# A change to a kernel

A Trainium2 kernel in raw Bass. Each change is traced through the code before it is run; then its result is given, and at the end why.

## The inputs

From the reference program:

~~~python
D_MODEL = 1024
BATCH = 1
SEQ = 1024
DEPTH = 1
MLA_HEADS = 8
MLA_Q_RANK = 384
MLA_KV_RANK = 256
MLA_NOPE = 128
MLA_ROPE = 64
MLA_V = 128
MLA_WIDTH = MLA_HEADS * MLA_V
RET_HEADS = 4
RET_QK = 256
RET_V = 512
RET_WIDTH = RET_HEADS * RET_V
RET_CHUNK = 128
ATTN_BLOCK = 128
ROPE_THETA = 10000.0
EPS = 1e-6
IN_SIZES = (MLA_Q_RANK, MLA_KV_RANK, MLA_ROPE, MLA_WIDTH,
            RET_HEADS * RET_QK, RET_HEADS * RET_QK, RET_WIDTH, RET_WIDTH,
            D_MODEL, D_MODEL)
IN_TOTAL = 384 + 256 + 64 + 1024 + 1024 + 1024 + 2048 + 2048 + 1024 + 1024
kernel_name = "hybrid_mla_retention_gated_block"
_drawn_inputs = setup_inputs
def setup_inputs(seed: int = 0) -> dict:
    key = jax.random.key(seed)
    ks = jax.random.split(key, 17)
    f32 = jnp.float32
    def w(k, shape, fan_in):
        return jax.random.normal(k, shape, f32) * (fan_in ** -0.5)
    def gain(k, shape):
        return 1.0 + 0.02 * jax.random.normal(k, shape, f32)
    x = jax.random.normal(ks[0], (BATCH, SEQ, D_MODEL), f32)
    c = jax.random.normal(ks[1], (BATCH, D_MODEL), f32)
    positions = (jnp.arange(SEQ, dtype=jnp.int32)[None, :]
                 + jax.random.randint(ks[2], (BATCH, 1), 0, 1024, dtype=jnp.int32))
    return {
        "x": x,
        "c": c,
        "positions": positions,
        "w_ada": w(ks[3], (DEPTH, D_MODEL, 3 * D_MODEL), D_MODEL),
        "b_ada": 0.02 * jax.random.normal(ks[4], (DEPTH, 3 * D_MODEL), f32),
        "g_pre": gain(ks[5], (DEPTH, D_MODEL)),
        "w_in": w(ks[6], (DEPTH, D_MODEL, IN_TOTAL), D_MODEL),
        "g_q": gain(ks[7], (DEPTH, MLA_Q_RANK)),
        "w_q_up": w(ks[8], (DEPTH, MLA_Q_RANK, MLA_HEADS * (MLA_NOPE + MLA_ROPE)), MLA_Q_RANK),
        "g_kv": gain(ks[9], (DEPTH, MLA_KV_RANK)),
        "w_kv_up": w(ks[10], (DEPTH, MLA_KV_RANK, MLA_HEADS * (MLA_NOPE + MLA_V)), MLA_KV_RANK),
        "g_ret": gain(ks[11], (DEPTH, RET_WIDTH)),
        "w_proj_mla": w(ks[12], (DEPTH, MLA_WIDTH, D_MODEL), MLA_WIDTH),
        "w_proj_ret": w(ks[13], (DEPTH, RET_WIDTH, D_MODEL), RET_WIDTH),
        "w_out": w(ks[14], (DEPTH, D_MODEL, D_MODEL), D_MODEL),
        "g_final": gain(ks[15], (D_MODEL,)),
    }
def setup_inputs(seed=0):
    import zlib
    import numpy as np
    out = dict(_drawn_inputs(seed))
    spreads = {}
    factors = {'b_ada': 2.751, 'g_pre': 4.631, 'g_q': 8.0, 'g_kv': 8.0, 'g_ret': 8.0, 'g_final': 2.849}
    for name, (base, spread) in spreads.items():
        noise = np.random.default_rng([zlib.crc32(name.encode()), seed]).standard_normal(out[name].shape)
        drawn = base * np.exp(spread * noise) if base else spread * noise
        out[name] = __import__('jax').numpy.asarray(drawn.astype(out[name].dtype))
    for name, factor in factors.items():
        out[name] = (out[name] * factor).astype(out[name].dtype)
    return out
~~~

## The kernel

This version passes the check below. Parts that the changes do not touch are left out, as marked.

~~~python
from contextlib import ExitStack
import numpy as np
import concourse.bass as bass
from concourse import mybir
F32 = mybir.dt.float32
F32R = mybir.dt.float32r
I32 = mybir.dt.int32
ALU = mybir.AluOpType
ACT = mybir.ActivationFunctionType
AX = mybir.AxisListType
P = 128
S = 1024
D = 1024
KD = D // P
NT = S // P
HALF = 512
EPS = 1e-6
Q_RANK, KV_RANK, ROPE = 384, 256, 64
KQ, KKV = Q_RANK // P, KV_RANK // P
H_MLA, NOPE, V_MLA = 8, 128, 128
SCALE = float(NOPE + ROPE) ** -0.5
H_RET, RET_QK, RET_V = 4, 256, 512
# ... lines 23 to 33 left out
KB = 1024
# ... lines 35 to 49 left out
SEQ = [("l", K_PE)] + [("l", n) for n in range(K_PE)]
# ... lines 51 to 57 left out
R_V = len(SEQ)
V_GROUPS, V_PARTS = H_RET, KD // 2
SEQ += [("r", n) for n in range(V_GROUPS * V_PARTS)]
FILL_UNITS = V_GROUPS * NT
R_MERGE = len(SEQ)
# ... lines 63 to 68 left out
QUADS = KD // 2
# ... lines 70 to 76 left out
SUM_BANKS, OTHER_BANKS = (6, 7, 5, 3), (1, 2, 4, 0)
ON_OTHER = (1, 3, 4)
# ... lines 79 to 97 stand in the diff
FORMS, FORM_SLOTS = 7, 5
FORM_AT = (24, 16, 28, 20, 32)
SUMS = 4
# ... lines 101 to 106 left out
WEIGHED_ASIDE = (3, 0, 1, 1)
CHUNKS = [1, 1, 1, 1, 2, 2, 2, 2]
BEFORE = [sum(CHUNKS[:i]) for i in range(NT + 1)]
FILL_START = 42
# ... lines 111 to 114 left out
CHUNK_STEPS = H_RET * NT
class Layer:
    def __init__(self, nc, sem, a, t, d, out, pools):
        self.nc, self.a, self.t, self.d, self.out = nc, a, t, d, out
        self.ones_r = t["ones_r"]
        def at(name, offset, shape, dt=F32):
            return nc.alloc_sbuf_tensor_at(name, shape, dt, offset=BASE + offset)
# ... lines 122 to 185 left out
        self.y_ret = [z("y_ret_stage_%d" % n, kb, [P, 4, P]) for n, kb in enumerate((36, 38, 32, 34))]
# ... lines 187 to 189 left out
        self.ret_t = [place[:, n, :] for place in (self.merge_t, late_t) for n in range(2)]
# ... lines 191 to 196 left out
        for n, (hi, lo) in enumerate(places):
            self.y_hi.append(at("y_hi_%d" % n, hi, [P, S], F32R))
            self.y_lo.append(at("y_lo_%d" % n, lo, [P, S], F32R))
            self.y_raw.append(at("y_raw_%d" % n, lo, [P, S]))
        self.t_raw, self.t_hi, self.t_lo = [], [], []
# ... lines 202 to 210 stand in the diff
        self.fifth_out = z("fifth_products", 16, [P, QUADS, HALF])
        self.second_out = z("first_and_sixth_products", 32, [P, QUADS, HALF])
# ... lines 213 to 225 left out
        stage_at = small.next
# ... lines 227 to 239 left out
                        z("v_stage_3", 96, [P, 2, HALF], F32R)]
# ... lines 241 to 248 stand in the diff
        self.silu_c = small.sb("silu_c", [P, KD])
# ... lines 250 to 258 left out
    def semaphores(self, sem):
# ... lines 260 to 267 stand in the diff
        self.squared = sem("squared")
# ... lines 269 to 290 left out
        self.w_lo_ready = sem("w_lo_ready")
# ... lines 292 to 299 stand in the diff
        self.form_summed = sem("form_product_summed")
# ... lines 301 to 307 left out
        self.split_lo_ready = sem("split_lo_ready")
# ... lines 309 to 316 stand in the diff
        self.gate_step = sem("gate_step")
        self.v_hi_ready = sem("v_hi_ready")
        self.v_lo_ready = sem("v_lo_ready")
        self.v_stored = [sem("v_stored_%d" % n) for n in range(3)]
        self.qk_loaded = [sem("qk_loaded_%d_then_t_operand_loaded_%d" % (n, n)) for n in range(2)]
        self.v_loaded = sem("v_head_loaded")
        self.head_gate_loaded = [sem("head_gate_then_second_block_loaded_%d" % n) for n in range(2)]
# ... lines 324 to 330 stand in the diff
        self.pt_lo_ready = sem("pt_lo_ready")
        self.pv_done = sem("pv_done")
        self.y_done = sem("y_done")
        self.y_stored = [sem("y_stored_%d_then_t_operand_loaded_%d" % (n, 2 + n)) for n in range(2)]
# ... lines 335 to 353 left out
        self.stats_done = sem("stats_done")
# ... lines 355 to 369 stand in the diff
        self.w_sums = self.form_sums
        self.ret_summed = sem("ret_product_summed")
        self.copied = self.rot_made
        self.c_full = self.h_full_ready
# ... lines 374 to 379 left out
        self.merge_step = sem("merge_step")
        self.merge_added = sem("merge_added")
# ... lines 382 to 392 left out
    def counts(self):
        self.filled = self.set_filled = 0
        self.fill_plan, self.set_plan = [], []
        done = FILL_START
# ... lines 397 to 399 left out
        for n in range(CHUNK_STEPS):
            first, between, last = 12 * max(n - 3, 0), n - 7, 16 * (n - CHUNK_STEPS + 4)
# ... lines 402 to 407 left out
        self.done, self.free, self.splits, self.store_count = {}, {}, {}, [0, 0, 0]
# ... lines 409 to 474 left out
        place = self.v_part_hi[(r - R_V) % V_PARTS] if R_V <= r < R_MERGE else self.w_hi[:, r % RING, :]
        return place[:, 0:self.weight(r)[1]]
    def lo_place(self, r):
        place = self.v_part_lo[(r - R_V) % V_PARTS] if R_V <= r < R_MERGE else self.w_lo[:, r % RING, :]
# ... lines 479 to 504 left out
        group, part = divmod(r - R_V, V_PARTS)
# ... lines 506 to 526 left out
        product, quad = divmod(u, QUADS)
# ... lines 528 to 561 left out
    def fill_product(self, m):
# ... lines 563 to 568 left out
        if pair % 4 in (0, 3):
            part, m = divmod(m, 12)
            half, m = divmod(m, 6)
            return 2 * pair + half, 2 * part + m // 3, m % 3
        half, m = divmod(m, UNIT)
        return 2 * pair + half, m // 3, m % 3
    def fill_unit_end(self, unit):
        pair, half = divmod(unit, 2)
# ... lines 577 to 589 left out
    def v_slot(self, unit):
        return 2 if unit in (1, FILL_UNITS - 1) else unit % 2
# ... lines 592 to 608 left out
    def set_units(self, step):
        done = self.units_after(self.set_plan, step)
# ... lines 611 to 627 stand in the diff
    def ret_bank(self, u):
        product, quad = divmod(u, QUADS)
        return (OTHER_BANKS if product in ON_OTHER else SUM_BANKS)[quad]
    def ret_block(self, tensor, gated):
        product, quad = divmod(gated, QUADS)
# ... lines 633 to 640 stand in the diff
# ... lines 641 to 669 left out
        for half in range(2):
# ... lines 671 to 733 left out
        for slot in range(4):
# ... lines 735 to 752 left out
        is_k, part = divmod(tile, 2)
# ... lines 754 to 844 left out
    def load_t(self, sp, unit):
        z_set, part = divmod(unit, 2 * KD)
        tile, half = divmod(part, 2)
# ... lines 848 to 852 left out
    def sync_retention(self, sp):
        d = self.d
        units = 0
        for n in range(CHUNK_STEPS):
# ... lines 857 to 870 left out
            if n + 4 < CHUNK_STEPS:
# ... lines 872 to 942 stand in the diff
            return
        e = quad + (QUADS if product == 5 else 0)
        if e == 0:
            sp.wait_ge(self.yr_done, CHUNK_STEPS)
        elif e >= 2:
            before = QUADS * (1 if e < 6 else 5) + (e - 2) % QUADS
# ... lines 949 to 951 left out
    def load_set0(self, sp, k):
# ... lines 953 to 958 left out
        for half in range(2):
            sp.wait_ge(self.y_stored[half], 16 * 2 * (k + 1))
        sp.dma_start(self.y_raw[k][:, :], self.d["y_mla"][k]).then_inc(self.set_loaded[k], 16)
# ... lines 962 to 968 stand in the diff
            sp.wait_ge(self.merge_added, 2 * KD - 1 + gated)
        tile = (lambda n: self.d["act_t"][H_MLA + GATES + KD + n])
        sp.dma_start(self.ret_t[place].rearrange("p (a n) -> p a n", n=P), self.ret_block(tile, gated))\
            .then_inc(self.ret_t_loaded[place], 16)
    def load_out_weight(self, sp, k):
# ... lines 974 to 986 stand in the diff
# ... lines 987 to 999 left out
            if u == 13:
                for gated in range(2, T_PLACES):
# ... lines 1002 to 1008 stand in the diff
                sp.wait_ge(self.w_sums, W_SUMS_FROM + QUADS * len(SUMMED))
# ... lines 1010 to 1031 left out
        for done in self.out_stored:
# ... lines 1033 to 1037 left out
    def gpsimd(self, pool):
# ... lines 1039 to 1073 left out
        for n in range(2, CHUNK_STEPS):
            if n == 9:
                for unit in range(units, FILL_UNITS):
# ... lines 1077 to 1108 stand in the diff
        for product in SUMMED:
            for quad in range(QUADS):
# ... lines 1111 to 1113 left out
                if product in SECOND_BLOCK:
                    e = quad + (QUADS if product == 5 else 0)
                    pool.wait_ge(self.second_loaded[e % 2], SECOND_FROM + 16 * (e // 2 + 1))
                    second = self.w_second[:, e % 2, :]
# ... lines 1118 to 1121 left out
                else:
                    pool.wait_ge(self.w_lo_ready, R_RET + QUADS * (product - 1) + quad + 1)
                    first, other = (kept, raw) if product == 2 else (raw, kept)
# ... lines 1125 to 1305 left out
        for half in range(2):
# ... lines 1307 to 1313 left out
        elif n in (1, 2, 3, 6):
# ... lines 1315 to 1331 left out
        source = self.out_stage[out]
# ... lines 1333 to 1371 left out
        elif s in self.v_splits:
# ... lines 1373 to 1488 left out
    def split_set(self, act, k):
# ... lines 1490 to 1497 stand in the diff
        place = 4 * (product % 2) + g
        self.nc.vector.tensor_tensor(self.t_lo[place][:, :, :], self.t_raw[place][:, :, :],
                                     self.t_hi[place][:, :, :].bitcast(F32), ALU.subtract).then_inc(self.t_lo_ready, 1)
    def split_out_weight(self, act, k):
        act.wait_ge(self.set_loaded[k], 32)
        self.nc.scalar.activation(self.out_hi[k][:, :], self.out_raw[k][:, :], ACT.Copy).then_inc(self.out_hi_ready, 1)
# ... lines 1504 to 1509 stand in the diff
            act.wait_ge(self.ret_summed, u + 1)
            self.split_weight(act, R_RET + u + RING)
            if product < 3:
# ... lines 1513 to 1523 stand in the diff
            if u == GATE_ROW_AT + KD:
                act.wait_ge(self.gate_step, KD)
                nc.scalar.activation(self.gate_hi[:, :], self.gate[:, :], ACT.Copy).then_inc(self.gate_step, 1)
# ... lines 1527 to 1544 left out
        product, quad = divmod(u, QUADS)
# ... lines 1546 to 1553 left out
        product, quad = divmod(u, QUADS)
# ... lines 1555 to 1564 left out
    def whole_turns(self, dve, b):
# ... lines 1566 to 1568 left out
        done = 7 * (1 - b)
# ... lines 1570 to 1576 left out
    def reduced_angles(self, dve, b):
        nc = self.nc
        ang, turns = self.ang[b][:, :], self.turns[b][:, :]
        done = 7 * (1 - b)
        for i, part in enumerate((TURN_1, TURN_2, TURN_3)):
# ... lines 1582 to 1591 left out
    def rot_products(self, dve, r):
        kind, i = SEQ[r]
        first = kind == "a"
# ... lines 1595 to 1600 left out
        for part in range(2):
# ... lines 1602 to 1606 left out
        done = 0
# ... lines 1608 to 1772 left out
        bank = self.p[:, self.form_bank(pair, (2, 3, None, 4, 1)[n - 2]), :]
        done = SUMS + 5 * pair
        second, third, fourth = self.out_stage[1:]
# ... lines 1776 to 1863 left out
    def merge_unit(self, dve, unit):
        nc = self.nc
        tile, half = divmod(unit, 2)
        gate = self.merge_t[:, unit % 2, :]
# ... lines 1868 to 1870 left out
        nc.vector.scalar_tensor_tensor(out=out, in0=gate, scalar=1.0, in1=self.p[:, self.merge_bank(unit), :],
                                       op0=ALU.add, op1=ALU.mult).then_inc(self.merge_added, 1)
    def merge_bank(self, unit):
        return 1 + unit % 2
# ... lines 1875 to 1904 stand in the diff
        if n:
            dve.wait_ge(self.masked, 3 * n)
        first, second = (p[:, self.inner_bank(n), part * P:part * P + P] for part in range(2))
        nc.vector.tensor_tensor(self.inner[:, :], first, self.t["causal_kq"][:, :], ALU.mult).then_inc(self.masked, 1)
# ... lines 1909 to 1917 left out
    def vector_retention(self, dve):
        nc, p, t = self.nc, self.p, self.t
        units = 0
        for n in range(CHUNK_STEPS):
# ... lines 1922 to 1943 left out
            if m < NT - 1:
                for half in range(2):
                    dve.wait_ge(self.r_hi_ready, 2 * self.states_before(n) + half + 1)
                    nc.vector.tensor_tensor(self.r_lo[:, half, :], p[:, 6 + half, :], self.r_hi[:, half, :].bitcast(F32),
                                            ALU.subtract).then_inc(self.r_lo_ready, 1)
# ... lines 1949 to 1951 left out
# ... lines 1952 to 1962 stand in the diff
# ... lines 1963 to 1966 left out
            if n in MERGE_SPLIT:
                self.lower_weight(dve, R_MERGE + MERGE_SPLIT.index(n))
            for k in SET0_SPLIT.get(n, ()):
# ... lines 1970 to 1975 stand in the diff
    def lower_set(self, dve, k):
        dve.wait_ge(self.set_hi_ready, k + 1)
        self.nc.vector.tensor_tensor(self.y_lo[k][:, :], self.y_raw[k][:, :], self.y_hi[k][:, :].bitcast(F32),
                                     ALU.subtract).then_inc(self.set_lo_ready, 1)
    def lower_out_weight(self, dve, k):
        dve.wait_ge(self.out_hi_ready, k + 1)
        self.nc.vector.tensor_tensor(self.out_lo[k][:, :], self.out_raw[k][:, :], self.out_hi[k][:, :].bitcast(F32),
                                     ALU.subtract).then_inc(self.out_lo_ready, 1)
    def weigh_gate(self, dve, k):
# ... lines 1985 to 1992 stand in the diff
        dve.wait_ge(self.gate_step, k)
        nc.vector.scalar_tensor_tensor(out=self.gate[:, :], in0=self.gate_w[:, k % 2, :], scalar=self.silu_c[:, k:k + 1],
                                       in1=self.gate[:, :], op0=ALU.mult, op1=ALU.add).then_inc(self.gate_step, 1)
    def vector_output(self, dve):
        nc, p = self.nc, self.p
        for u in range(RET_UNITS):
# ... lines 1999 to 2006 left out
            elif u == GATE_ROW_AT + KD:
                dve.wait_ge(self.gate_step, KD + 1)
                nc.vector.tensor_tensor(self.gate_lo[:, :], self.gate[:, :], self.gate_hi[:, :].bitcast(F32), ALU.subtract)\
                    .then_inc(self.gate_step, 1)
# ... lines 2011 to 2017 stand in the diff
                dve.wait_ge(self.gate_step, KD + 4)
                nc.vector.tensor_scalar(self.gate[:, :], self.gate[:, :], 0.5, None, ALU.mult)\
# ... lines 2020 to 2182 left out
        even, odd = (slice(e, KD, 2) for e in range(2))
        low, high = slice(0, HALF), slice(HALF, S)
        sums = [(self.h_sum_hi[n], self.h_sum_lo[n]) for n in range(SUMS)]
# ... lines 2186 to 2219 left out
        i, slot = SEQ[r][1], r % RING
# ... lines 2221 to 2441 left out
    def ret_products(self, pe, u):
# ... lines 2443 to 2449 stand in the diff
                         (self.i_lo_ready, CHUNK_STEPS))[max(quad - 1, 0)])
# ... lines 2451 to 2468 stand in the diff
            last = self.nc.tensor.matmul(out, self.w_lo[:, slot, cut], x_hi, start=False, stop=k == KD - 1,
                                         skip_group_check=True)
        last.then_inc(self.ret_summed, 1)
    def tensor_merge(self, pe):
# ... lines 2473 to 2480 stand in the diff
                    last = self.nc.tensor.matmul(out, self.ones_r[:, :], self.gate_lo[:, cut], start=False, stop=True)
                last.then_inc(self.row_sums, 1)
            self.ret_products(pe, u)
    def tensor_output(self, pe):
        nc, p = self.nc, self.p
        def products(n, half, k):
# ... lines 2487 to 2490 left out
            nc.tensor.matmul(out, high, self.out_hi[k][:, cut], start=(k == 0), stop=False)
# ... lines 2492 to 2497 stand in the diff
            for n in range(2):
                for half in range(2):
                    last = products(n, half, k)
                    if k == KD - 1:
# ... lines 2502 to 2508 stand in the diff
                if n >= 4:
# ... lines 2510 to 2513 left out
def build(nc, a, out):
    with ExitStack() as ctx:
        def sem(name):
            return ctx.enter_context(nc.semaphore(name))
        def scratch(name, shape, dt=F32):
            return nc.dram_tensor(name, shape, dt, kind="Internal").ap()
        d = {
# ... lines 2521 to 2526 left out
            "qr_hl": scratch("qr_hl", (2, 2, P, 2, S)),
            "v_hl": scratch("v_hl", (H_MLA // 2, P, NT, 4 * V_MLA)),
# ... lines 2529 to 2535 stand in the diff
            "arena": arena,
# ... lines 2537 to 2559 left out
def shape_constants():
# ... lines 2561 to 2571 left out
    later = f[None, :] > f[:, None]
# ... lines 2573 to 2577 left out
def kernel(**inputs):
# ... lines 2579 to 2589 left out
    w_ret = inputs["w_proj_ret"][0]
# ... lines 2591 to 2602 left out
    arrays = {
# ... lines 2604 to 2613 left out
        .reshape(PAIRS, 2, P, KD // 2, 2, P).transpose(0, 2, 1, 4, 3, 5).reshape(PAIRS, P, 2, D),
# ... lines 2615 to 2621 stand in the diff
        "w_out": inputs["w_out"][0].reshape(KD, P, D),
# ... lines 2623 to 2635 left out
~~~

## The check

Each version is built for the chip and then run in the instruction-level simulator with its race detector on. The run must end, and the outputs must be finite and agree with the reference within bounds. A version can fail by a data race, a semaphore race, a deadlock, NaN or inf, wrong values, a read of memory that it has not written, or a refusal by the build. The simulator fills memory that was never written with NaN and refuses most reads of bytes that still belong to an earlier tile.

## Change 1, to the kernel above

~~~diff
--- before.py
+++ after.py
@@ -79,19 +79,20 @@
 GATED = (3, 4, 5, 6)
 T_PLACES = 4
 T_GROUPS = 4
-YR_FROM, HALF_FROM, HALF_STORED_FROM, SECOND_FROM = 16, 64, (208, 192), 64
-OPERAND_FROM, T_FROM, W_SUMS_FROM, COPIED_FROM = (384, 384, 256, 256), 5, 100, 8
-C_FULL_FROM, FOURTH_FROM, RET_T_FROM = KD, 64, (16 * KD, 16 * KD, 64, 64)
+YR_FROM, SECOND_FROM = 16, 64
+OPERAND_FROM, T_FROM, W_SUMS_FROM, COPIED_FROM = (384, 384, 256, 256, 64, 64, 64, 64), 5, 100, 8
+C_FULL_FROM, RET_T_FROM = KD, (16 * KD, 16 * KD, 64, 64)
+PAIR_CHUNKS = NT // 2
 GROUPS_SPLIT = ((0, 1), (2,), (3,), ())
 GATE_ROW_AT, GATE_ROW_UNIT = 4, 24
-OUT_SPLIT = {18: (0,), 23: (1,), 25: (2, 3), 26: (4, 5), 27: (6, 7)}
+OUT_SPLIT = {15: (0,), 23: (1,), 25: (2, 3), 26: (4, 5), 27: (6, 7)}
 OUT_ORDER = (1, 3, 5, 7, 0, 2, 4, 6)
 SEQ += [("s", u) for u in range(RET_UNITS)]
 R_END = len(SEQ)
 R_LAST_V = SEQ.index(("v", 3))
 OUT_BANKS = [(1, 2), (4, 0), (6, 7), (5, 3)]
-T_LOAD = {29: (0, 1), 30: (2, 3)}
-T_SPLIT = {30: (0, 1), 31: (2, 3)}
+T_LOAD = {29: (0, 1), 30: (2,)}
+T_SPLIT = {30: (0, 1), 31: (2,)}
 FILL_BANKS = (2, 1, 3)
 GATE_PAIRS = ACT_TILES // 2
 PAIRS = GATE_PAIRS + (4 * H_RET - RAW) // 2
@@ -202,9 +203,9 @@
         for slot in range(2):
             for g in range(T_GROUPS):
                 hi, lo = places[4 * slot + g]
-                self.t_hi.append(at("t_hi_%d_%d" % (slot, g), hi, [P, 2, HALF], F32R))
-                self.t_lo.append(at("t_lo_%d_%d" % (slot, g), lo, [P, 2, HALF], F32R))
-                self.t_raw.append(at("t_raw_%d_%d" % (slot, g), lo, [P, 2, HALF]))
+                self.t_hi.append(at("t_hi_%d_%d" % (slot, g), hi, [P, PAIR_CHUNKS, 2 * P], F32R))
+                self.t_lo.append(at("t_lo_%d_%d" % (slot, g), lo, [P, PAIR_CHUNKS, 2 * P], F32R))
+                self.t_raw.append(at("t_raw_%d_%d" % (slot, g), lo, [P, PAIR_CHUNKS, 2 * P]))
         self.w_second = z("w_second", 56, [P, 2, D])
         self.w_kept = z("w_kept_sum", 40, [P, QUADS, D])
         self.first_out = z("first_products", 24, [P, QUADS, HALF])
@@ -241,8 +242,6 @@
         self.raw_stage = [nc.alloc_sbuf_tensor_at("raw_stage_0", [P, S], F32, offset=stage_at),
                           z("raw_stage_1", 24, [P, S]), z("raw_stage_2", 28, [P, S])]
         self.gate = nc.alloc_sbuf_tensor_at("gate_row", [P, D], F32, offset=stage_at)
-        self.half_sum = [nc.alloc_sbuf_tensor_at("half_sum_%d" % n, [P, 4, P], F32, offset=stage_at + 2 * n * KB)
-                         for n in range(2)]
         self.gate_lo = nc.alloc_sbuf_tensor_at("gate_row_lo", [P, D], F32R, offset=stage_at)
         self.mod = small.sb("mod", [P, 16])
         self.ss, self.root, self.rstd = (small.sb(n, [P, NT]) for n in ("x_sumsq", "x_root", "x_rstd"))
@@ -260,8 +259,8 @@
         self.cols_loaded = sem("cols_and_consts_loaded")
         self.ident_loaded = sem("ident_loaded")
         self.ones_ready = sem("ones_ready")
-        self.x_loaded = [sem("x_pair_loaded_then_y_ret_stored_0_%d" % n) for n in range(4)]
-        self.ada_loaded = [sem("ada_loaded_then_y_ret_stored_1_%d" % n) for n in range(4)]
+        self.x_loaded = [sem("x_pair_loaded_%d_then_%s_%d_stored" % (n, ("y_ret_even", "y_ret_odd")[n // 2], n % 2)) for n in range(4)]
+        self.ada_loaded = [sem("ada_loaded_%d_then_sums_%s_%d_stored" % (n, ("1_2", "3_4")[n // 2], n % 2)) for n in range(4)]
         self.late_loaded = sem("late_consts_and_mla_tables_loaded")
         self.pos_loaded = sem("positions_loaded")
         self.silu_ready = sem("silu_c_and_first_shares_ready")
@@ -292,8 +291,7 @@
         self.summed = sem("tile_summed")
         self.evicted = sem("half_tile_evicted")
         self.stored = [sem("half_tile_stored_%d" % n) for n in range(4)]
-        self.pair_loaded = [sem("w_pair_even_loaded_then_half_sum_2_stored"),
-                            sem("w_pair_odd_loaded_then_half_sum_3_stored")]
+        self.pair_loaded = [sem("w_pair_even_loaded"), sem("w_pair_odd_loaded")]
         self.form_sums = sem("w_form_sums_then_ret_weight_sums")
         self.form_hi = sem("form_hi_ready")
         self.form_lo = sem("form_lo_ready")
@@ -309,8 +307,7 @@
         self.rot_made = sem("rot_products_then_first_and_fifth_products_copied")
         self.rot_added = sem("rot_added")
         self.split_stored = [sem("split_stored_%d" % n) for n in range(3)]
-        self.v_up_stored = [sem("v_up_stored_%d_then_%s" % (n, later)) for n, later in
-                            enumerate(("first_half_loaded", "other_half_loaded", "half_sum_1_stored"))]
+        self.v_up_stored = [sem("v_up_stored_%d_then_t_operand_loaded_%d" % (n, 4 + n)) for n in range(3)]
         self.raw_stored = sem("raw_tile_stored")
         self.upv_summed = sem("upv_summed")
         self.gate_w_loaded = [sem("gate_w_even_loaded"), sem("gate_w_odd_loaded")]
@@ -324,7 +321,7 @@
         self.score_done = sem("score_done")
         self.neg_done = sem("neg_max_done")
         self.exp_done = sem("exp_done_then_ret_gate_3_loaded")
-        self.recip_done = sem("recip_done_then_half_sum_4_stored")
+        self.recip_done = sem("recip_done_then_t_operand_loaded_7")
         self.prob_done = sem("prob_done_then_ret_gate_2_loaded")
         self.turned = sem("prob_turned")
         self.pt_hi_ready = sem("pt_hi_ready")
@@ -355,15 +352,12 @@
         self.ret_normed = sem("ret_normed")
         self.out_turned = sem("out_turned")
         self.yr_done = sem("y_ret_done")
-        self.yr_stored = [self.x_loaded, self.ada_loaded]
-        self.half_loaded = self.v_up_stored[:2]
-        self.half_stored = self.pair_loaded
+        self.y_even_stored, self.y_odd_stored = self.x_loaded[:2], self.x_loaded[2:]
+        self.sums_12_stored, self.sums_34_stored = self.ada_loaded[:2], self.ada_loaded[2:]
         self.t_sums_done = sem("token_sums_done")
-        self.t_sum_stored = self.v_up_stored[2]
-        self.fourth_stored = self.recip_done
         self.set_loaded = [sem("set_or_out_w_tile_loaded_%d" % n) for n in range(KD)]
         self.set0_free = sem("set_0_free")
-        self.t_operand_loaded = self.qk_loaded + self.y_stored
+        self.t_operand_loaded = self.qk_loaded + self.y_stored + self.v_up_stored + [self.recip_done]
         self.t_hi_ready = self.c_hi_ready
         self.t_lo_ready = self.c_lo_ready
         self.second_loaded = self.head_gate_loaded
@@ -611,17 +605,10 @@
         return 0 if done < 2 else done if done == 2 * KD else min(done, 2 * KD - 2)
     def units_after(self, plan, step):
         return plan[min(step, len(plan) - 1)] // UNIT if step >= 0 else 0
-    def t_sums_before(self, k):
-        return sum(3 if n // NT % 2 else 1 for n in range(1, k, 2))
-    def other_sums(self, k):
-        return sum(n // NT % 2 for n in range(1, k, 2))
-    def first_sums_stored(self, k):
-        odd_head = k // NT % 2
-        done = sum(n // NT % 2 == odd_head for n in range(1, k + 1, 2))
-        return (self.fourth_stored, FOURTH_FROM + 16 * done) if odd_head else (self.t_sum_stored, HALF_FROM + 16 * done)
-    def yr_stored_by(self, n):
-        h, m = divmod(n, NT)
-        return self.yr_stored[h % 2][n % 4], YR_FROM + 16 * (2 * (h // 2) + m // 4 + 1)
+    def store_done(self, which, k):
+        return which[k // 2 % 2], YR_FROM + 16 * (k // 4 + 1)
+    def stored_until(self, which, k):
+        return [self.store_done(which, n) for n in (k - 2, k)]
     def gated_unit(self, u):
         product, quad = divmod(u, QUADS)
         return QUADS * GATED.index(product) + quad if product in GATED else None
@@ -633,8 +620,11 @@
         tile, odd = 2 * quad + product // 2, 1 - product % 2
         return tensor(tile).rearrange("p (a e n) -> p a e n", e=2, n=P)[:, :, odd, :]
     def t_source(self, product):
-        quads, sums = self.d["y_quads"], self.d["t_sums"]
-        return (quads[0, 0], sums[0], sums[1], quads[1, 1], quads[1, 0], sums[2], sums[3])[product]
+        tensor, half, stored = (("y_even", 0, self.y_even_stored), ("sums_12", 0, self.sums_12_stored),
+                                ("sums_12", 1, self.sums_12_stored), ("y_odd", 0, self.y_odd_stored),
+                                ("y_even", 1, self.y_even_stored), ("sums_34", 0, self.sums_34_stored),
+                                ("sums_34", 1, self.sums_34_stored))[product]
+        return self.d[tensor][:, :, :, 2 * P * half:2 * P * (half + 1)], stored
     def m_hi_at(self, k, n):
         if k % 2 == 0:
             return self.m_hi_even[:, k // 2, n * P:(n + 1) * P]
@@ -872,71 +862,43 @@
                 self.load_qk_chunk(sp, n + 4)
             h, m = divmod(n, NT)
             if n % 2 and n >= 3:
-                self.store_first_sums(sp, n - 2)
-                self.store_other_sum(sp, n - 2)
-            if n % 2 and h % 2:
-                self.load_first_half(sp, n)
-            if n % 2 == 0 and n and (n - 1) // NT % 2:
-                self.load_other_half(sp, n - 1)
-            if n == CHUNK_STEPS - 1:
-                for g in range(T_GROUPS - 1):
-                    self.load_t_operand(sp, 1, g)
-            sp.wait_ge(self.yr_done, n + 1)
-            sp.dma_start(self.chunk_of(d["y_quads"][h % 2, m % 2], n), self.y_ret[n % 4][:, :, :])\
-                .then_inc(self.yr_stored[h % 2][n % 4], 16)
+                if n == CHUNK_STEPS - 1:
+                    self.load_t_operand(sp, 0, T_GROUPS - 1, n - 1)
+                    for g in range(T_GROUPS - 1):
+                        self.load_t_operand(sp, 1, g, n - 4)
+                self.store_sums(sp, n - 2)
+            self.store_y(sp, n)
             if n + 3 < CHUNK_STEPS:
                 self.load_gate_chunk(sp, n + 3)
             for g in T_LOAD.get(n, ()):
-                self.load_t_operand(sp, 0, g)
-    def chunk_of(self, rows, n):
-        h, m = divmod(n, NT)
-        return rows[4 * (h // 2):4 * (h // 2) + 4].rearrange("a p n -> p a n")[:, :, m // 2 * P:(m // 2 + 1) * P]
-    def store_first_sums(self, sp, k):
-        odd_head = k // NT % 2
-        before = self.t_sums_before(k)
-        if odd_head:
-            sp.wait_ge(self.t_sums_done, before + 1)
-            sp.dma_start(self.chunk_of(self.d["t_sums"][1], k), self.half_sum[0][:, :, :]).then_inc(self.half_stored[0], 16)
-        sp.wait_ge(self.t_sums_done, before + (2 if odd_head else 1))
-        sp.dma_start(self.chunk_of(self.d["t_sums"][3 if odd_head else 0], k), self.y_ret[(k - 1) % 4][:, :, :])\
-            .then_inc(self.first_sums_stored(k)[0], 16)
-    def store_other_sum(self, sp, k):
-        if k // NT % 2:
-            sp.wait_ge(self.t_sums_done, self.t_sums_before(k) + 3)
-            sp.dma_start(self.chunk_of(self.d["t_sums"][2], k), self.half_sum[1][:, :, :]).then_inc(self.half_stored[1], 16)
-    def load_first_half(self, sp, k):
-        if k == NT + 1:
-            sp.wait_ge(self.v_stored[0], 16 * sum(self.v_slot(unit) == 0 for unit in range(FILL_UNITS)))
+                self.load_t_operand(sp, 0, g, n - 1)
+    def store_y(self, sp, n):
+        h, c = n // NT, n % NT // 2
+        sp.wait_ge(self.yr_done, n + 1)
+        if n % 2 == 0:
+            sp.dma_start(self.d["y_even"][h, c], self.y_ret[n % 4][:, :, :].rearrange("p a n -> p (a n)"))\
+                .then_inc(self.store_done(self.y_even_stored, n)[0], 16)
         else:
-            sp.wait_ge(self.half_stored[0], HALF_STORED_FROM[0] + 16 * self.other_sums(k))
-        sp.wait_ge(*self.first_sums_stored(k // NT * NT - 1))
-        sp.dma_start(self.half_sum[0][:, :, :], self.chunk_of(self.d["t_sums"][0], k)).then_inc(self.half_loaded[0], 16)
-    def load_other_half(self, sp, k):
-        if k > NT + 1:
-            sp.wait_ge(self.half_stored[1], HALF_STORED_FROM[1] + 16 * self.other_sums(k))
-        sp.wait_ge(*self.yr_stored_by(self.last_in_slot(k)))
-        sp.dma_start(self.half_sum[1][:, :, :], self.chunk_of(self.d["y_quads"][0, 1], k)).then_inc(self.half_loaded[1], 16)
-    def last_in_slot(self, k):
-        return k - k % NT - NT + 4 + k % 4
-    def load_t_operand(self, sp, product, g):
+            sp.dma_start(self.d["y_odd"][h, c], self.y_ret[n % 4][:, 2:4, :].rearrange("p a n -> p (a n)"))\
+                .then_inc(self.store_done(self.y_odd_stored, n)[0], 16)
+    def store_sums(self, sp, k):
+        h, c = k // NT, k % NT // 2
+        for done, tensor, which, slot in ((2, "sums_12", self.sums_12_stored, k % 4), (4, "sums_34", self.sums_34_stored, (k - 1) % 4)):
+            sp.wait_ge(self.t_sums_done, 4 * (k // 2) + done)
+            sp.dma_start(self.d[tensor][h, c], self.y_ret[slot][:, :, :].rearrange("p a n -> p (a n)"))\
+                .then_inc(self.store_done(which, k)[0], 16)
+    def load_t_operand(self, sp, product, g, last=CHUNK_STEPS - 1):
+        source, stored = self.t_source(product)
         if product < 2:
             k = 4 * product + g
             sp.wait_ge(*((self.set0_free, k + 1) if k < KD - 1 else (self.merge_summed, 2 * KD)))
         else:
             sp.wait_ge(self.ret_summed, QUADS * (product - 1))
-        if g == 0:
-            if product in (0, 3, 4):
-                last = (CHUNK_STEPS - NT if product == 0 else CHUNK_STEPS) - (1 if product == 3 else 2)
-                for n in (last - 2, last):
-                    sp.wait_ge(*self.yr_stored_by(n))
-            elif product in (1, 6):
-                sp.wait_ge(*self.first_sums_stored(CHUNK_STEPS - 1 - (NT if product == 1 else 0)))
-            else:
-                half = 0 if product == 2 else 1
-                sp.wait_ge(self.half_stored[half], HALF_STORED_FROM[half] + 16 * CHUNK_STEPS // 4)
-        sp.dma_start(self.t_raw[4 * (product % 2) + g][:, :, :],
-                     self.t_source(product)[2 * g:2 * g + 2].rearrange("k p n -> p k n"))\
-            .then_inc(self.t_operand_loaded[g], 16)
+        if g in (0, T_GROUPS - 1):
+            for done in self.stored_until(stored, last):
+                sp.wait_ge(*done)
+        sp.dma_start(self.t_raw[4 * (product % 2) + g][:, :, :], source[g].rearrange("c p n -> p c n"))\
+            .then_inc(self.t_operand_loaded[4 * (product % 2) + g], 16)
     def load_second(self, sp, u):
         product, quad = divmod(u, QUADS)
         if product not in SECOND_BLOCK:
@@ -962,7 +924,7 @@
     def load_ret_t(self, sp, gated):
         place = gated % T_PLACES
         if gated >= T_PLACES:
-            sp.wait_ge(self.merge_added, 2 * KD + gated - T_PLACES + 1)
+            sp.wait_ge(self.merge_step, gated - T_PLACES + 1)
         elif gated >= 2:
             sp.wait_ge(self.gate_step, KD)
         else:
@@ -974,13 +936,11 @@
         sp.dma_start(self.out_raw[k][:, :], self.a["w_out"][k]).then_inc(self.set_loaded[k], 16)
     def sync_output(self, sp):
         a, d = self.a, self.d
-        self.load_other_half(sp, CHUNK_STEPS - 1)
         self.load_weight(sp, R_RET + RING)
-        self.load_t_operand(sp, 1, T_GROUPS - 1)
-        self.store_first_sums(sp, CHUNK_STEPS - 1)
         self.load_weight(sp, R_RET + RING + 1)
         self.load_second(sp, QUADS)
-        self.store_other_sum(sp, CHUNK_STEPS - 1)
+        self.store_sums(sp, CHUNK_STEPS - 1)
+        self.load_t_operand(sp, 1, T_GROUPS - 1)
         for u in range(1, RET_UNITS):
             self.load_weight(sp, R_RET + u + RING + 1)
             self.load_second(sp, u + RING + 1)
@@ -1002,7 +962,7 @@
                     self.load_ret_t(sp, gated)
             elif T_PLACES <= u - 11 < 2 * KD:
                 self.load_ret_t(sp, u - 11)
-            if u == 17:
+            if u == 13:
                 sp.wait_ge(self.c_full, C_FULL_FROM + QUADS)
                 self.load_out_weight(sp, 0)
             elif u == 21:
@@ -1077,32 +1037,24 @@
                     self.store_fill(pool, unit)
             self.rotate_chunk(pool, n)
             if n >= 4 and n % 2 == 0:
-                self.first_sums(pool, n - 3)
-            elif n >= 5:
-                self.other_sum(pool, n - 4)
+                self.token_sums(pool, n - 3)
         for k in (CHUNK_STEPS - 3, CHUNK_STEPS - 1):
-            self.first_sums(pool, k)
-            self.other_sum(pool, k)
+            self.token_sums(pool, k)
         self.gpsimd_output(pool)
-    def first_sums(self, pool, k):
+    def token_sums(self, pool, k):
         nc = self.nc
-        before = self.t_sums_before(k)
-        even, odd = self.y_ret[(k - 1) % 4][:, :, :], self.y_ret[k % 4][:, :, :]
+        before = 4 * (k // 2)
+        even, odd = self.y_ret[(k - 1) % 4], self.y_ret[k % 4]
+        b11, b21, b12, b22 = even[:, 0:2, :], even[:, 2:4, :], odd[:, 0:2, :], odd[:, 2:4, :]
         pool.wait_ge(self.yr_done, k + 1)
-        pool.wait_ge(*self.yr_stored_by(k - 1))
-        if k // NT % 2 == 0:
-            nc.gpsimd.tensor_tensor(even, odd, even, ALU.subtract).then_inc(self.t_sums_done, 1)
-            return
-        half = self.half_sum[0][:, :, :]
-        pool.wait_ge(self.half_loaded[0], HALF_FROM + 16 * (self.other_sums(k) + 1))
-        nc.gpsimd.tensor_tensor(half, odd, half, ALU.subtract).then_inc(self.t_sums_done, 1)
+        nc.gpsimd.tensor_tensor(b12, b12, b11, ALU.subtract).then_inc(self.t_sums_done, 1)
         pool.wait_ge(self.t_sums_done, before + 1)
-        nc.gpsimd.tensor_tensor(even, even, half, ALU.subtract).then_inc(self.t_sums_done, 1)
-    def other_sum(self, pool, k):
-        if k // NT % 2:
-            half = self.half_sum[1][:, :, :]
-            pool.wait_ge(self.half_loaded[1], HALF_FROM + 16 * (self.other_sums(k) + 1))
-            self.nc.gpsimd.tensor_tensor(half, self.y_ret[k % 4][:, :, :], half, ALU.subtract).then_inc(self.t_sums_done, 1)
+        pool.wait_ge(*self.store_done(self.y_odd_stored, k))
+        nc.gpsimd.tensor_tensor(b22, b22, b12, ALU.subtract).then_inc(self.t_sums_done, 1)
+        pool.wait_ge(self.t_sums_done, before + 2)
+        pool.wait_ge(*self.store_done(self.y_even_stored, k - 1))
+        nc.gpsimd.tensor_tensor(b11, b22, b11, ALU.subtract).then_inc(self.t_sums_done, 1)
+        nc.gpsimd.tensor_tensor(b21, b21, b22, ALU.subtract).then_inc(self.t_sums_done, 1)
     def gpsimd_output(self, pool):
         nc = self.nc
         pool.wait_ge(self.yr_done, CHUNK_STEPS)
@@ -1490,8 +1442,8 @@
         act.wait_ge(self.set_loaded[k], 16)
         self.nc.scalar.activation(self.y_hi[k][:, :], self.y_raw[k][:, :], ACT.Copy).then_inc(self.set_hi_ready, 1)
     def high_t(self, act, product, g):
-        act.wait_ge(self.t_operand_loaded[g], OPERAND_FROM[g] + 16 * (product + 1))
         place = 4 * (product % 2) + g
+        act.wait_ge(self.t_operand_loaded[place], OPERAND_FROM[place] + 16 * (product // 2 + 1))
         self.nc.scalar.activation(self.t_hi[place][:, :, :], self.t_raw[place][:, :, :], ACT.Copy).then_inc(self.t_hi_ready, 1)
     def low_t(self, dve, product, g):
         dve.wait_ge(self.t_hi_ready, T_FROM + T_GROUPS * product + g + 1)
@@ -1504,6 +1456,7 @@
     def scalar_output(self, act):
         nc, p = self.nc, self.p
         consts = self.t["consts"]
+        self.high_t(act, 0, T_GROUPS - 1)
         self.split_weight(act, R_RET + RING - 1)
         for u in range(RET_UNITS):
             product, quad = divmod(u, QUADS)
@@ -1513,11 +1466,15 @@
                 if u == 0:
                     act.wait_ge(self.yr_done, CHUNK_STEPS)
                 elif u == 2 * QUADS:
-                    for n in range(CHUNK_STEPS - 4, CHUNK_STEPS):
-                        act.wait_ge(*self.yr_stored_by(n))
-                    act.wait_ge(*self.first_sums_stored(CHUNK_STEPS - 1))
+                    for which in (self.y_odd_stored, self.sums_12_stored, self.sums_34_stored):
+                        for done in self.stored_until(which, CHUNK_STEPS - 1):
+                            act.wait_ge(*done)
                 copy = (self.first_out, self.fifth_out, self.second_out)[product]
                 nc.scalar.activation(copy[:, quad, :], p[:, self.ret_bank(u), :], ACT.Copy).then_inc(self.copied, 1)
+            if 0 <= u - 3 * QUADS - 1 < QUADS:
+                back = u - 3 * QUADS - 1
+                act.wait_ge(self.merge_added, 2 * KD + back + 1)
+                nc.scalar.activation(p[:, OTHER_BANKS[back], :], self.first_out[:, back, :], ACT.Copy).then_inc(self.copied, 1)
             if product < RET_PRODUCTS - 1:
                 for g in GROUPS_SPLIT[quad]:
                     self.high_t(act, product + 1, g)
@@ -1875,30 +1832,27 @@
     def ret_outputs(self, dve, u):
         nc = self.nc
         product, quad = divmod(u, QUADS)
-        if product < 3:
+        if product < 2:
             return
-        bank = self.p[:, self.ret_bank(u), :]
-        first, fifth, second = (x[:, quad, :] for x in (self.first_out, self.fifth_out, self.second_out))
+        bank, other = self.p[:, self.ret_bank(u), :], self.p[:, OTHER_BANKS[quad], :]
+        if product == 2:
+            dve.wait_ge(self.copied, COPIED_FROM + 2 * QUADS + quad + 1)
+            nc.vector.tensor_tensor(other, other, self.second_out[:, quad, :], ALU.add).then_inc(self.c_full, 1)
+            return
         dve.wait_ge(self.ret_summed, u + 1)
-        if product < 5:
-            dve.wait_ge(self.copied, COPIED_FROM + (2 * QUADS if product == 3 else 0) + quad + 1)
-            nc.vector.tensor_tensor(bank, bank, second if product == 3 else first, ALU.add).then_inc(self.c_full, 1)
-        elif product == 5:
+        if product == 5:
             dve.wait_ge(self.copied, COPIED_FROM + QUADS + quad + 1)
-            nc.vector.tensor_tensor(fifth, bank, fifth, ALU.add).then_inc(self.c_full, 1)
-        if product < 6:
-            dve.wait_ge(self.c_full, C_FULL_FROM + self.gated_unit(u) + 1)
-        self.add_gated(dve, u, fifth if product == 5 else bank)
-    def add_gated(self, dve, u, block):
+            nc.vector.tensor_tensor(other, bank, self.fifth_out[:, quad, :], ALU.add).then_inc(self.c_full, 1)
+            dve.wait_ge(self.c_full, C_FULL_FROM + QUADS + quad + 1)
+            bank = other
         gated = self.gated_unit(u)
         place = gated % T_PLACES
-        gate = self.ret_t[place]
         dve.wait_ge(self.ret_t_loaded[place], RET_T_FROM[place] + 16 * (gated // T_PLACES + 1))
-        self.nc.vector.scalar_tensor_tensor(out=gate, in0=gate, scalar=1.0, in1=block, op0=ALU.add, op1=ALU.mult)\
+        nc.vector.scalar_tensor_tensor(out=bank, in0=self.ret_t[place], scalar=1.0, in1=bank, op0=ALU.add, op1=ALU.mult)\
             .then_inc(self.merge_step, 1)
         dve.wait_ge(self.merge_step, gated + 1)
         out = self.ret_block(lambda n: self.merged[n][:, :], gated)
-        self.nc.vector.tensor_tensor(out, out, gate.rearrange("p (a n) -> p a n", n=P), ALU.add).then_inc(self.merge_added, 1)
+        nc.vector.tensor_tensor(out, out, bank.rearrange("p (a n) -> p a n", n=P), ALU.add).then_inc(self.merge_added, 1)
     def low_chunk(self, dve, n):
         nc, p = self.nc, self.p
         dve.wait_ge(self.inner_done, n + 1)
@@ -1952,11 +1906,8 @@
             dve.wait_ge(self.gc_loaded[n % 3], 16 * (n // 3 + 1))
             if n in (2, 3):
                 dve.wait_ge(self.v_stored[1], 16 * sum(self.v_slot(unit) == 1 for unit in range(FILL_UNITS)))
-            elif n >= 4 and n % 2:
-                dve.wait_ge(*self.yr_stored_by(n - 4))
-                dve.wait_ge(self.t_sums_done, self.t_sums_before(n - 2))
             elif n >= 4:
-                dve.wait_ge(*self.first_sums_stored(n - 3))
+                dve.wait_ge(*(self.store_done(self.sums_12_stored, n - 4) if n % 2 else self.store_done(self.sums_34_stored, n - 3)))
             nc.vector.tensor_tensor(self.y_ret[n % 4][:, :, :], p[:, 0, :].rearrange("p (a n) -> p a n", n=P),
                                     self.gate_chunk[:, n % 3, :, :], ALU.mult).then_inc(self.yr_done, 1)
             if n + 2 < CHUNK_STEPS:
@@ -1970,6 +1921,7 @@
                 self.lower_set(dve, k)
             for g in T_SPLIT.get(n, ()):
                 self.low_t(dve, 0, g)
+        self.low_t(dve, 0, T_GROUPS - 1)
         for unit in range(units, 2 * KD):
             self.merge_unit(dve, unit)
         self.lower_weight(dve, R_MERGE + KD - 1 + RING)
@@ -1985,8 +1937,6 @@
         nc = self.nc
         dve.wait_ge(self.gate_w_loaded[k % 2], 16 * (k // 2 + 1))
         if k == 0:
-            for done, before in zip(self.half_stored, HALF_STORED_FROM):
-                dve.wait_ge(done, before + 16 * CHUNK_STEPS // 4)
             nc.vector.tensor_scalar(self.gate[:, :], self.gate_w[:, 0, :], self.silu_c[:, 0:1], None, ALU.mult)\
                 .then_inc(self.gate_step, 1)
             return
@@ -2011,7 +1961,7 @@
             elif u == GATE_ROW_UNIT:
                 dve.wait_ge(self.row_sums, 7)
                 dve.wait_ge(self.rows_loaded, 16)
-                for half, bank in enumerate(OTHER_BANKS[2:]):
+                for half, bank in enumerate(OTHER_BANKS[:2]):
                     cut = slice(half * HALF, (half + 1) * HALF)
                     nc.vector.tensor_tensor(self.gate[:, cut], p[:, bank, :], self.b_gate[:, cut], ALU.add)\
                         .then_inc(self.gate_step, 1)
@@ -2443,7 +2393,7 @@
         product, quad = divmod(u, QUADS)
         slot = (R_RET + u) % RING
         out = self.p[:, self.ret_bank(u), :]
-        fresh = product in (0, 1, 4)
+        fresh = product < 2
         pe.wait_ge(self.w_lo_ready, R_RET + u + 1)
         if product == 0:
             pe.wait_ge(*((self.r_lo_ready, 2 * self.states_before(CHUNK_STEPS)), (self.k_lo_ready, CHUNK_STEPS),
@@ -2451,18 +2401,22 @@
         elif product == 1:
             pe.wait_ge(*((self.merge_added, 2 * KD - 1), (self.merge_added, 2 * KD), (self.ret_normed, CHUNK_STEPS),
                          (self.yr_done, CHUNK_STEPS))[quad])
-        elif product in (2, 3, 5):
-            pe.wait_ge(self.copied, COPIED_FROM + QUADS * (0, 1, 2)[(2, 3, 5).index(product)] + quad + 1)
+        elif product == 2:
+            pe.wait_ge(self.copied, COPIED_FROM + quad + 1)
+        elif product == 3:
+            pe.wait_ge(self.c_full, C_FULL_FROM + quad + 1)
         elif product == 4:
-            pe.wait_ge(self.merge_step, quad + 1)
+            pe.wait_ge(self.copied, COPIED_FROM + 3 * QUADS + quad + 1)
+        elif product == 5:
+            pe.wait_ge(self.copied, COPIED_FROM + 2 * QUADS + quad + 1)
         else:
-            pe.wait_ge(self.c_full, C_FULL_FROM + 2 * QUADS + quad + 1)
+            pe.wait_ge(self.c_full, C_FULL_FROM + QUADS + quad + 1)
         for k in range(KD):
             g, part = divmod(k, 2)
             if quad == 0 and part == 0:
                 pe.wait_ge(self.t_lo_ready, T_FROM + T_GROUPS * product + g + 1)
             place, cut = T_GROUPS * (product % 2) + g, slice(k * P, (k + 1) * P)
-            x_hi, x_lo = self.t_hi[place][:, part, :], self.t_lo[place][:, part, :]
+            x_hi, x_lo = (x[place][:, :, part * P:(part + 1) * P] for x in (self.t_hi, self.t_lo))
             self.nc.tensor.matmul(out, self.w_hi[:, slot, cut], x_hi, start=fresh and k == 0, stop=False,
                                   skip_group_check=True)
             self.nc.tensor.matmul(out, self.w_hi[:, slot, cut], x_lo, start=False, stop=False, skip_group_check=True)
@@ -2473,8 +2427,8 @@
         for u in range(RET_UNITS):
             if u == GATE_ROW_UNIT:
                 pe.wait_ge(self.gate_step, KD + 2)
-                pe.wait_ge(self.merge_step, 2 * QUADS)
-                for half, bank in enumerate(OTHER_BANKS[2:]):
+                pe.wait_ge(self.merge_added, 2 * KD + 2 * QUADS + 2)
+                for half, bank in enumerate(OTHER_BANKS[:2]):
                     cut = slice(half * HALF, (half + 1) * HALF)
                     out = self.p[:, bank, :]
                     self.nc.tensor.matmul(out, self.ones_r[:, :], self.gate_hi[:, cut], start=True, stop=False)
@@ -2492,6 +2446,7 @@
             nc.tensor.matmul(out, high, self.out_lo[k][:, cut], start=False, stop=False)
             return nc.tensor.matmul(out, low, self.out_hi[k][:, cut], start=False, stop=(k == KD - 1))
         pe.wait_ge(self.gate_step, KD + 4)
+        pe.wait_ge(self.merge_added, 2 * KD + 3 * QUADS)
         for k in range(KD):
             pe.wait_ge(self.m_lo_ready, k // 2 + 1 + (QUADS if k % 2 else 0))
             pe.wait_ge(self.out_lo_ready, k + 1)
@@ -2502,7 +2457,7 @@
                         last.then_inc(self.out_summed, 1)
         for n in range(2, NT):
             if n < 4:
-                pe.wait_ge(self.merge_step, 3 * QUADS + 2 * (n - 1))
+                pe.wait_ge(self.merge_added, 2 * KD + 3 * QUADS + 2 * (n - 1))
             if n == NT // 2:
                 pe.wait_ge(self.m_lo_ready, 3 * QUADS)
             for half in range(2):
@@ -2529,7 +2484,9 @@
             "qk": scratch("qk_chunks", (H_RET, NT, P, 4 * P)),
             "k_rope": scratch("k_rope", (P, 2, S)),
             "y_mla": scratch("y_mla", (H_MLA, P, S)),
-            "y_quads": scratch("y_quads", (2, 2, KD, P, HALF)), "t_sums": scratch("t_sums", (4, KD, P, HALF)),
+            "y_even": scratch("y_even", (H_RET, PAIR_CHUNKS, P, 4 * P)), "y_odd": scratch("y_odd", (H_RET, PAIR_CHUNKS, P, 2 * P)),
+            "sums_12": scratch("sums_12", (H_RET, PAIR_CHUNKS, P, 4 * P)),
+            "sums_34": scratch("sums_34", (H_RET, PAIR_CHUNKS, P, 4 * P)),
         }
         arena = Arena(nc, 0)
         t = {
@@ -2615,7 +2572,7 @@
         "w_dense": np.concatenate([
             tiles(np.concatenate([w_in[:, :640], k_pe, k_pe, turned[:, paired:]], axis=1)),
             w_v, tiles(inputs["w_proj_mla"][0])]),
-        "w_ret": w_ret.reshape(2, 2, 4, P, QUADS, 2, P).transpose(4, 5, 1, 3, 0, 2, 6).reshape(4 * QUADS, P, D),
+        "w_ret": w_ret.reshape(H_RET, 2, 2, P, QUADS, 2, P).transpose(4, 5, 1, 3, 0, 2, 6).reshape(4 * QUADS, P, D),
         "w_q_up": tiles(np.concatenate([w_q[:, :, :NOPE].reshape(Q_RANK, -1)] + q_rope, axis=1)),
         "w_k_up": tiles(w_kv[:, :, :NOPE].reshape(KV_RANK, -1)),
         "w_v_up": w_kv_v,
~~~

### Trace

1. Inventory, in diff order.
 - Constants: `OPERAND_FROM` has 8 entries, `OUT_SPLIT` moves weight 0 to u=15, and `T_LOAD`/`T_SPLIT` drop group 3.
 - t tiles become [P, 4, 256]. `half_sum` is removed.
 - Semaphores are remapped (x_loaded, ada_loaded, v_up_stored, recip_done). Store helpers and `t_source` are rewritten.
 - The sync loop gets `store_y`, `store_sums` and earlier or later operand loads. `load_ret_t` waits on `merge_step`. Out weight 0 loads at u=13.
 - Pool gets `token_sums`. ACT gets `high_t(0,3)` and four copies into OTHER banks.
 - DVE `ret_outputs` works in PSUM. y_ret guards change, `weigh_gate` loses waits, and the gate row moves to banks 1,2.
 - PE waits and `fresh` change. DRAM scratch and the `w_ret` layout change.

2. Do the new blocks still form the same product? The K halves were head parity and are now `a` 0:2 and 2:4 of each head. `w_ret.reshape(H_RET, 2, 2, P, QUADS, 2, P)` with the same transpose puts the K half outside and orders tiles as 2*head+part. PE takes g=k//2 as head and part=k%2, reading `x[place][:, :, part*P:...]`, which is [128, 4, 128], so 512 columns. A store holds (a n), so half 0 of `y_even` is b11 and half 1 is b21; `y_odd` holds only b22. Pool makes T1=b12-b11, T2=b22-T1, T3=T2-b11=b22-b12, and b21-T2. The old sums had the same values and signs, in the same product order. Tile size is 4*256*4 = 4096 bytes, as before. The layouts agree.

3. Are y_ret slots overwritten too early? Pool's first op changes b12, which is never stored raw. The second waits y_odd stored, the third y_even stored. Even n=4 on DVE waits sums_34 of k=1 (32 on semaphore 0), stored after `t_sums_done` 4. Odd n=5 waits only sums_12 of k=1, yet pool ops 3 and 4 read b22 of that slot. DVE already waited sums_34 of k=1 at n=4, which requires both ops, so the slot is free. At n=30 and 31 the waits are for k=27, by the same rule.

4. Do shared DMA counts get mixed? The Trainium skill's DMA page says intermediate counts can mix when two DMAs share a semaphore. y_even uses [0] for n=0,4,..28 and [1] for n=2,..30, reaching 16+16*8=144. Store 4 needs `yr_done` 5, behind DVE's n=4 wait, behind pool's wait for store 0. sums_12 of k+4 likewise needs the y step that waited for k. None overlap before the matching wait.

5. Operand loads. At n=29, g=0 waits stores 26 (128 on [1]) and 28 (144 on [0]); groups 1 and 2 need only up to n=22. At n=31, g=3 waits 28 and 30. Product 1, g=0 waits sums 25 and 27, both 128; heads 0-2 end at 23. Its g=3 follows `store_sums(31)` and waits both at 144. Later products wait at g=0, ahead of g=1,2 on the same issuing queue. Place counts are FROM+16*(product//2+1); reload of product+2 waits `ret_summed`, after the earlier split. The new bases of 64 match old `HALF_FROM` and `FOURTH_FROM`.

6. Could moving group 3 deadlock? Sync at n=31 waits `set0_free` 4 to 7, then stores sums(29). DVE step 31 needs only sums(27), so it does not depend on that store. DVE's `low_t(0,3)` precedes the remaining merge units, as it did in step 31. ACT's `high_t(0,3)` stands before `split_weight(R_RET + RING - 1)`, the partner of DVE's `lower_weight` after those units. Reversed, these might have crossed; as written they do not. ACT's retention tail is left out. In `sync_output`, load of T1 group 3 needs only pool and merge progress; PE units 0-3 use product 0.

7. Removed waits. Half buffers lay at stage_at; nothing writes them now. The dropped `v_stored[0]` wait protected a stage there: does `self.gate` need it? The gate is written from vector_output after 32 retention chunks, and head 3's V, including slot-0 unit 30, must have been stored and loaded first. The V-load wait itself is left out. Fewer sums DMAs exist there, so the `half_stored` waits have no object.

8. PSUM values. P0 is on banks 6,7,5,3 and P1 on 1,2,4,0, both fresh. P2 adds to P0 and ACT copies it to second_out (copied 17..20). DVE's product 2 forms P1+P0+P2 in OTHER, c_full 9..12; P3 waits for that and accumulates. DVE and ACT writes leave bits unchanged, per the Trainium skill's PSUM page; P1 set all these columns and no start=True intervenes, so P3 adds. After `merge_added` 17, ACT copies P0 into bank 1; P4 waits copied 21 and adds, giving P0+P4. P5 adds to SUM, DVE writes bank+fifth_out to OTHER (c_full 13..16), and P6 waits this and adds to SUM. All match the old formulas.

9. Legality and same-engine hazards. Each DVE instruction has one PSUM tensor input: bank with ret_t, bank with fifth_out or second_out, merged with bank. Outputs are fp32. ACT reads back its own first_out: ordering comes from `merge_added`, behind DVE's wait for copied 17, so all four writes completed. The gated multiply is followed by `merge_step`. OTHER rewrite in product 5 follows waits for product 4's `merge_step`; quad 3's last read, the add into merged, is covered by product 5's first `merge_step` wait.

10. Does ACT's copy form a cycle? At u=16 it needs `merge_added` 20; gated 2,3 loads are at sync u=13, with `gate_step` 8. PE 12..15 need c_full from product 2. Unit 16 needs copied 21, made at ACT u=13; unit 19 needs copied 24, made at u=16 after `ret_summed` 17. The chain moves forward. Gated 4 loads at sync u=15 after `merge_step` 1; ret_t is now only read by that instruction.

11. Bank ownership at the end. Gate row writes banks 1,2 after `merge_added` 26, covering gated 8 and 9. Output rows 0,1 use (1,2),(4,0) after gate_step and `merge_added` 28. Rows 2 and 3 use (6,7),(5,3) after 30 and 32. Each reader is finished.

12. Early reuse at 32 KiB: second_out overlays y_ret. At u=8 ACT waits y_odd, sums_12 and sums_34 through 31; y_even is implied by pool's wait before sums_34. Out weight 0 now waits c_full 12 at u=13, when second_out's last read is over; the old threshold was the same. c_full now totals 16 rather than 20; any wait in the omitted out-weight lines cannot be checked, and the printed u=21 one uses `w_sums`.

13. The riskiest new access is ACT's P0 copy into an OTHER bank before P4; `act.wait_ge(self.merge_added, 2 * KD + back + 1)` and PE's copied wait close it. No printed line yields a fault; the residual risk is an omitted out-weight placement or c_full wait. The forecast is a pass.

Verdict before the run: it passes the check (chance of passing: 80 in 100).

### Result

The version passed the check. It also gave the right result on a Trainium2 chip.

## Why change 1 passed

A near version failed with a semaphore race:

~~~text
SemaphoreRace: Activation (I-4905) waits for semaphore $193 y_stored_0_then_t_operand_loaded_2 >= 272, which can be met by SP (I-1320) (incremented it to 272) and also by SP (I-1332) (incremented it to 288): on hardware the wait may pass after either.
~~~

From that version to this one:

~~~diff
--- before.py
+++ after.py
@@ -81,5 +81,5 @@
 T_GROUPS = 4
 YR_FROM, SECOND_FROM = 16, 64
-OPERAND_FROM, T_FROM, W_SUMS_FROM, COPIED_FROM = (384, 384, 256, 256), 5, 100, 8
+OPERAND_FROM, T_FROM, W_SUMS_FROM, COPIED_FROM = (384, 384, 256, 256, 64, 64, 64, 64), 5, 100, 8
 C_FULL_FROM, RET_T_FROM = KD, (16 * KD, 16 * KD, 64, 64)
 PAIR_CHUNKS = NT // 2
@@ -308,5 +308,5 @@
         self.rot_added = sem("rot_added")
         self.split_stored = [sem("split_stored_%d" % n) for n in range(3)]
-        self.v_up_stored = [sem("v_up_stored_%d" % n) for n in range(3)]
+        self.v_up_stored = [sem("v_up_stored_%d_then_t_operand_loaded_%d" % (n, 4 + n)) for n in range(3)]
         self.raw_stored = sem("raw_tile_stored")
         self.upv_summed = sem("upv_summed")
@@ -322,5 +322,5 @@
         self.neg_done = sem("neg_max_done")
         self.exp_done = sem("exp_done_then_ret_gate_3_loaded")
-        self.recip_done = sem("recip_done")
+        self.recip_done = sem("recip_done_then_t_operand_loaded_7")
         self.prob_done = sem("prob_done_then_ret_gate_2_loaded")
         self.turned = sem("prob_turned")
@@ -358,5 +358,5 @@
         self.set_loaded = [sem("set_or_out_w_tile_loaded_%d" % n) for n in range(KD)]
         self.set0_free = sem("set_0_free")
-        self.t_operand_loaded = self.qk_loaded + self.y_stored
+        self.t_operand_loaded = self.qk_loaded + self.y_stored + self.v_up_stored + [self.recip_done]
         self.t_hi_ready = self.c_hi_ready
         self.t_lo_ready = self.c_lo_ready
@@ -899,5 +899,5 @@
                 sp.wait_ge(*done)
         sp.dma_start(self.t_raw[4 * (product % 2) + g][:, :, :], source[g].rearrange("c p n -> p c n"))\
-            .then_inc(self.t_operand_loaded[g], 16)
+            .then_inc(self.t_operand_loaded[4 * (product % 2) + g], 16)
     def load_second(self, sp, u):
         product, quad = divmod(u, QUADS)
@@ -1443,6 +1443,6 @@
         self.nc.scalar.activation(self.y_hi[k][:, :], self.y_raw[k][:, :], ACT.Copy).then_inc(self.set_hi_ready, 1)
     def high_t(self, act, product, g):
-        act.wait_ge(self.t_operand_loaded[g], OPERAND_FROM[g] + 16 * (product + 1))
         place = 4 * (product % 2) + g
+        act.wait_ge(self.t_operand_loaded[place], OPERAND_FROM[place] + 16 * (product // 2 + 1))
         self.nc.scalar.activation(self.t_hi[place][:, :, :], self.t_raw[place][:, :, :], ACT.Copy).then_inc(self.t_hi_ready, 1)
     def low_t(self, dve, product, g):
~~~

The easiest place to break is the split of token operands into t tiles. At n = 31 SP issues `self.load_t_operand(sp, 1, g, n - 4)` for groups 0 to 2, before `store_sums(sp, n - 2)`. For group 2 the waits printed in that step before the load are stored counts and `set0_free`. None of them names ACT's `high_t(act, 0, 2)`. `T_SPLIT` puts group 2 at step 31 in DVE's printed loop; ACT's own loop is left out.

In the near version products 0 and 1 of one group shared `t_operand_loaded[g]`. With base 256, product 0 brings group 2 to 272 and product 1 brings it to 288. The message shows exactly that: ACT waits for 272, and SP's I-1320 (to 272) or I-1332 (to 288) can meet the wait. The rule is the message's. The Trainium skill's DMA page gives the reason: two DMAs in flight on one semaphore mix their partial increments, so ACT could split a tile that has not fully landed.

Here `.then_inc(self.t_operand_loaded[4 * (product % 2) + g], 16)` gives the two loads separate semaphores: place 2 waits for 256 + 16 = 272, and place 6 waits for 64 + 16 = 80. Within a place the next user is product + 2. Its load waits `ret_summed` at `QUADS * (product - 1)`. PE reaches that count only after `t_lo_ready` of the earlier product, which lies behind ACT's wait.

The trace in hindsight. The forecast was right. Step 5 decided it: "Place counts are FROM+16*(product//2+1)", with the reload behind `ret_summed`. It did not say that products 0 and 1 would otherwise share a semaphore. Step 4 stated the shared-semaphore rule but applied it to stores only. Step 13 ranked ACT's copy into an OTHER bank as riskiest, while the near run failed on the operand loads.

The older kernel also shared these semaphores. There `load_first_half(sp, n)` stood before the product 1 loads and waited on `half_stored[0]` through chunk 29's store, which SP had issued after the product 0 load of group 2; that wait likely ordered the product 1 loads after that load's increment. Steps 6, 7 and 12 rested partly on left-out lines. The pass settles their doubts for the simulator, and the chip run gave the right result.

To carry over. When a change moves a DMA load earlier on its queue, check for each semaphore it increments that the consumer of the previous load has already passed its wait, that the moved load is ordered after the previous load's full increment, that the consumer waits for the total of both loads, or that the two loads in flight use separate semaphores with recounted bases.
